# A change to a kernel

A Trainium2 kernel in Tile for eight cores. Each change is traced through the code before it is run; then its result is given, and at the end why.

## The inputs

From the reference program:

~~~python
D_MODEL = 2048
BATCH = 1
SEQ = 512
DEPTH = 2
CHUNK = 64
N_MEM = 256
N_EVEN = (DEPTH + 1) // 2
N_ODD = DEPTH // 2
EPS = 1e-6
A_HEADS = 8
A_HEAD_DIM = 128
A_WIDTH = A_HEADS * A_HEAD_DIM
A_CONV = 4
B_HEADS = 8
B_QK_DIM = 64
B_QK_WIDTH = B_HEADS * 2 * B_QK_DIM
B_V_DIM = 2 * B_QK_DIM
B_WIDTH = B_HEADS * B_V_DIM
Q_BLOCK = 128
ROPE_THETA = 10000.0
C_WIDTH = D_MODEL
C_CONV = 3
M_HEADS = 4
M_HEAD_DIM = 128
M_WIDTH = M_HEADS * M_HEAD_DIM
AB_SIZES = (3 * A_WIDTH, A_WIDTH, A_HEADS, A_HEADS, B_QK_WIDTH, B_QK_WIDTH, B_WIDTH, B_WIDTH)
AB_IN = 4 * A_WIDTH + 2 * A_HEADS + 2 * B_QK_WIDTH + 2 * B_WIDTH
AB_OUT = A_WIDTH + B_WIDTH
kernel_name = 'hybrid_gdn_diffattn_shortconv_trunk'
_drawn_inputs = setup_float32
def setup_float32(seed: int = 0) -> dict:
    key = jax.random.key(0)
    ks = jax.random.split(key, 22)
    f32 = jnp.float32
    def normal(k, shape, scale):
        return jax.random.normal(k, shape, f32) * scale
    def gain(k, shape):
        return 1.0 + normal(k, shape, 0.05)
    dt = jnp.exp(jax.random.uniform(ks[10], (N_EVEN, A_HEADS), f32, math.log(1e-3), math.log(1e-1)))
    return {
        'x': normal(ks[0], (BATCH, SEQ, D_MODEL), 1.0),
        'mem': normal(ks[1], (BATCH, N_MEM, D_MODEL), 1.0),
        'norm_pre': gain(ks[2], (DEPTH, D_MODEL)),
        'norm_post': gain(ks[3], (DEPTH, D_MODEL)),
        'xattn_norm_pre': gain(ks[4], (DEPTH, D_MODEL)),
        'xattn_norm_post': gain(ks[5], (DEPTH, D_MODEL)),
        'mem_norm': gain(ks[6], (DEPTH, D_MODEL)),
        'ab_w_in': normal(ks[7], (N_EVEN, D_MODEL, AB_IN), D_MODEL ** -0.5),
        'a_conv': normal(ks[8], (N_EVEN, A_CONV, 3 * A_WIDTH), A_CONV ** -0.5),
        'a_A_log': jnp.log(jax.random.uniform(ks[9], (N_EVEN, A_HEADS), f32, 1.0, 16.0)),
        'a_dt_bias': jnp.log(jnp.expm1(dt)),
        'a_out_norm': gain(ks[11], (N_EVEN, A_HEAD_DIM)),
        'b_lambda': normal(ks[12], (N_EVEN, 4, B_QK_DIM), 0.1),
        'b_out_norm': gain(ks[13], (N_EVEN, B_V_DIM)),
        'ab_w_out': normal(ks[14], (N_EVEN, AB_OUT, D_MODEL), AB_OUT ** -0.5),
        'c_w_in': normal(ks[15], (N_ODD, D_MODEL, 4 * C_WIDTH), D_MODEL ** -0.5),
        'c_conv': normal(ks[16], (N_ODD, C_CONV, C_WIDTH), C_CONV ** -0.5),
        'c_w_out': normal(ks[17], (N_ODD, C_WIDTH, D_MODEL), C_WIDTH ** -0.5),
        'm_w_q': normal(ks[18], (DEPTH, D_MODEL, 2 * M_WIDTH), D_MODEL ** -0.5),
        'm_w_kv': normal(ks[19], (DEPTH, D_MODEL, 2 * M_WIDTH), D_MODEL ** -0.5),
        'm_w_o': normal(ks[20], (DEPTH, M_WIDTH, D_MODEL), M_WIDTH ** -0.5),
    }
def setup_float32(seed=0):
    import zlib
    import numpy as np
    out = dict(_drawn_inputs(seed))
    spreads = {}
    factors = {}
    for name, (base, spread) in spreads.items():
        noise = np.random.default_rng([zlib.crc32(name.encode()), seed]).standard_normal(out[name].shape)
        drawn = base * np.exp(spread * noise) if base else spread * noise
        out[name] = jnp.asarray(drawn.astype(out[name].dtype))
    for name, factor in factors.items():
        out[name] = (out[name] * factor).astype(out[name].dtype)
    return out
def setup_inputs():
    return {k: jnp.asarray(v).astype(jnp.bfloat16) for k, v in setup_float32(0).items()}
~~~

## The kernel

This version passes the check below. Parts that the changes do not touch are left out, as marked.

~~~python
import math
import ml_dtypes
import numpy as np
import concourse.bass as bass
from concourse import mybir
BF = mybir.dt.bfloat16
F32 = mybir.dt.float32
ALU = mybir.AluOpType
ACT = mybir.ActivationFunctionType
AX = mybir.AxisListType
P = 128
T = 512
D = 2048
NM = 256
# ... lines 15 to 17 left out
GROUPS = [list(range(8))]
# ... lines 19 to 53 left out
    for lv in range(7):
        s = 1 << lv
        same = (i[:, None] // (2 * s)) == (i[None, :] // (2 * s))
# ... lines 57 to 72 left out
def kernel(tc, ins, outs):
    nc = tc.nc
    V, S, G, PE, SP = nc.vector, nc.scalar, nc.gpsimd, nc.tensor, nc.sync
# ... lines 76 to 82 left out
    def dram(nm):
        t = ins[nm]
        return t.tensor if hasattr(t, "tensor") else t
    with (
        tc.sbuf_pool(name="wp", bufs=1) as wp,
        tc.sbuf_pool(name="ap", bufs=1) as ap,
        tc.sbuf_pool(name="sp", bufs=2) as sp,
# ... lines 90 to 92 left out
    ):
        def gd(shape=None, dt=F32, name="gd"):
            return gdp.tile(shape or [P, T], dt, tag="gd", name=name)
        def pj(shape=None, dt=F32, name="pj"):
            return pjp.tile(shape or [P, T], dt, tag="pj", name=name)
        def st(shape=None, dt=F32, name="st"):
            return stp.tile(shape or [P, T], dt, tag="st", name=name)
        ipc = tc.sbuf_pool(name="ip", bufs=1)
        ip = ipc.__enter__()
        S.preload_act_table_set("natural_log_exp_and_others")
        h0g = ap.tile([P, 16, T], BF, tag="gat", bufs=2, name="h0g")
        xv = ins["x"][0].rearrange("(t p) f -> t p f", p=P)
        xt = [ip.tile([P, D], BF, name="xt%d" % t) for t in range(4)]
        idt = ap.tile([P, P], BF, name="idt")
        gx = ap.tile([P, 16], BF, name="gx")
        gm = ap.tile([P, 2, 16], BF, name="gm")
        gr = ip.tile([P, P], BF, name="gr")
        gr2 = ap.tile([P, P], BF, name="gr2")
        V.memset(gr[:], 0.0)
        V.memset(gr2[:], 0.0)
# ... lines 113 to 118 stand in the diff
                out=gr[4 * s : 4 * s + 4, :],
                in_=ins["a_conv"][0, :, bass.ds(pid * 128 + s * 1024, 128)],
            )
        SP.dma_start(out=xt[2][:], in_=xv[2])
        SP.dma_start(out=xt[3][:], in_=xv[3])
        ident = idt[:]
# ... lines 125 to 128 left out
        i2048 = ap.tile([P, P], BF, name="i2048")
# ... lines 130 to 139 left out
        segoff = dict(ka=1024, qa=0, va=2048, qb=4112, kb=4112 + 1024, vb=4112 + 2048, za=3072, zb=4112 + 3072)
        wseg = {}
        wbg = wp.tile([P, 16, 16], BF, name="wbg")
        def load_seg(t, a, s):
            SP.dma_start(out=t[:, :, a, :], in_=wv[:, :, bass.ds(pid * 128 + segoff[s], 128)])
            wseg[s] = t[:, :, a, :]
# ... lines 146 to 154 stand in the diff
        cb = ap.tile([P, cb_np.shape[1]], BF, name="cb")
        SP.dma_start(out=cb[:], in_=cb_dram[:, :])
        load_seg(wbig[1], 1, "qb")
        for nm, base in (("norm_post", 0), ("xattn_norm_pre", 4), ("xattn_norm_post", 8)):
            SP.dma_start(out=gr2[base : base + 4, :], in_=ins[nm].rearrange("l (a f) -> (l a) f", f=P))
        SP.dma_start(out=gr2[14:16, :], in_=ins["norm_pre"][1:2, bass.ds(pid * 256, 256)].rearrange("l (a f) -> (l a) f", f=P))
        SP.dma_start(out=gr2[20:21, :], in_=ins["a_out_norm"][:, :])
        SP.dma_start(out=gr2[21:22, :], in_=ins["b_out_norm"][:, :])
        SP.dma_start(out=gr2[64:70, :], in_=ins["c_conv"][0].rearrange("j (a f) -> (j a) f", f=P))
        load_seg(wbig[2], 0, "kb")
        xin = ap.tile([P, 4, 256], BF, name="xin")
        SP.dma_start(out=xin[:], in_=ins["x"][0].rearrange("(t p) f -> p t f", p=P)[:, :, bass.ds(pid * 256, 256)])
        load_seg(wbig[2], 1, "vb")
        lpb = ap.tile([P, 256], BF, name="lpb")
        SP.dma_start(out=lpb[:], in_=bass.AP(tensor=dram("b_lambda"), offset=0, ap=[[0, P], [1, 256]]))
        load_seg(wbig[3], 0, "za")
        load_seg(wbig[3], 1, "zb")
        SP.dma_start(out=gm[:], in_=ins["mem_norm"].rearrange("l (p k) -> p l k", k=16))
        mt = ap.tile([P, 2, 16 * NM], BF, tag="gat", bufs=2, name="mt")
        memT = mt[:, 0].rearrange("p (k t) -> p k t", k=16)
        xm = mt[:, 1].rearrange("p (t d) -> p t d", t=2)
        SP.dma_start(out=xm, in_=ins["mem"][0].rearrange("(t p) f -> p t f", p=P))
        wkv, wq, wo, wout = {}, {}, {}, {}
# ... lines 178 to 180 left out
        wout["ab"] = wp.tile([P, 16, 256], BF, name="wo_ab")
        SP.dma_start(out=wout["ab"][:], in_=ins["ab_w_out"][0].rearrange("(k p) c -> p k c", p=P))
        def load_q(l, pool):
            wq[l] = pool.tile([P, 16, 2, P], BF, name="wq%d" % l)
            wo[l] = pool.tile([P, 4, 256], BF, name="wo%d" % l)
            res = []
            for a in range(2):
                res.append(SP.dma_start(
                    out=wq[l][:, :, a, :],
                    in_=ins["m_w_q"][l].rearrange("(k p) c -> p k c", p=P)[:, :, bass.ds((pid // 2) * 128 + a * 512, 128)],
                ))
            res.append(SP.dma_start(out=wo[l][:], in_=ins["m_w_o"][l].rearrange("(k p) c -> p k c", p=P)))
            return res
# ... lines 194 to 199 left out
        def after(dma, other, why):
            tc.add_manual_dep(
                dma.ins, other.ins.name,
                mybir.DependencyInfo(mybir.DependencyClass.Sync, mybir.DependencyReason.DATA), reason=why,
            )
        def gather(dst, src, pat="R p f -> S p R f", stream=None):
            with tc.collective(replica_groups=GROUPS, shared_outs=[dst], sems=1, stream=stream) as cc:
                (recv,) = cc.sems
                cc.remote_dma_broadcast_einops(dst, src, remote_sem=recv, repeat=pat)
                cc.wait_inc(recv, 16, acquire=[dst])
        def rsqrt(out, in_, lnscale=None, scale=1.0):
            S.activation(out, in_, ACT.Ln, bias=kb_t[: out.shape[0], 0:1], scale=scale)
            S.activation(out, out, ACT.Exp, scale=-0.5, bias=kb_t[: out.shape[0], 1:2] if lnscale else 0.0)
        def silu(out, z, e):
            S.activation(e, z, ACT.Exp, scale=-1.0)
            V.tensor_scalar(e, e, 1e18, 1.0, ALU.min, ALU.add)
            S.activation(e, e, ACT.Ln)
            S.activation(e, e, ACT.Exp, scale=-1.0)
            V.tensor_tensor(out, z, e, ALU.mult)
        man = tc.manual_schedule(engines={mybir.EngineType.PE, mybir.EngineType.Activation, mybir.EngineType.DVE})
        man.__enter__()
        ss = ap.tile([P, 8], F32, name="ss")
        rt = ap.tile([P, 8], F32, name="rt")
# ... lines 223 to 247 stand in the diff
        def rowcast(name, r, n):
            b = sp.tile([P, 4, P], F32, tag="fa", name="rb_" + name)
            V.tensor_copy(b[:, :n, :], r.unsqueeze(2).to_broadcast([P, n, P]))
            ps = st(name="rps_" + name)
            for t in range(n):
                PE.matmul(ps[:, t * P : t * P + P], b[:, t, :], IDF, start=True, stop=True)
            o = ap.tile([P, n * P], F32, name="row_" + name)
            V.tensor_copy(o[:], ps[:, : n * P])
            return o
        gtb = ap.tile([P, P], BF, name="gtb")
        cdg = ap.tile([P, 18, P], BF, name="cdg")
# ... lines 259 to 261 left out
        def conv_diag(seg):
            V.tensor_tensor(
                cdg[:, 4 * seg : 4 * seg + 4, :], ident.unsqueeze(1).to_broadcast([P, 4, P]),
                gtb[:, 4 * seg : 4 * seg + 4].unsqueeze(2).to_broadcast([P, 4, P]), ALU.mult,
            )
# ... lines 267 to 269 left out
        xo = ap.tile([P, 2, 2, 256], F32, name="xo")
# ... lines 271 to 283 left out
        def gain(nm, l, ft):
            b = {"norm_post": 0, "xattn_norm_pre": 4, "xattn_norm_post": 8, "norm_pre": 12}[nm]
            c = b + 2 * l + ft
            return gt[:, c : c + 1]
        ipc.__exit__(None, None, None)
        gpc = tc.sbuf_pool(name="gp", bufs=1, reuse_waits="tile")
        gp = gpc.__enter__()
        todo, pending = [], []
# ... lines 292 to 294 left out
        live = set()
# ... lines 296 to 312 left out
        def step():
            for it in list(pending):
                if next(it, "end") == "end":
                    pending.remove(it)
# ... lines 317 to 330 left out
                e = sp.tile([P, T], F32, tag="th", name="th_" + s)
# ... lines 332 to 342 left out
                sq = sp.tile([P, T], BF, tag="sq", name="sq_" + s)
# ... lines 344 to 347 left out
                rn = sp.tile([P, T], F32, tag="fb", name="rn_" + s)
# ... lines 349 to 356 left out
            def run(ps):
                e = sp.tile([P, T], F32, tag="th", name="th_" + s)
                S.activation(e[:], ps[:], ACT.Exp, scale=-1.0)
                yield
                V.tensor_scalar(e[:], e[:], 1e18, 1.0, ALU.min, ALU.add)
                S.activation(e[:], e[:], ACT.Ln)
                S.activation(e[:], e[:], ACT.Exp, scale=-1.0)
                yield
                zs = gp.tile([P, T], BF, name="zs_" + s)
                V.tensor_tensor(zs[:], ps[:], e[:], ALU.mult)
                live.discard(s)
                zT[s] = zs
            return run
        rT = {}
        def st_rope(s):
            def run(ps):
# ... lines 373 to 378 left out
                t1 = sp.tile([P, T], BF, tag="t1", name="t1_" + s)
                G.tensor_tensor(t1[:], raw[:], C("cos"), ALU.mult)
                yield
                t2 = sp.tile([P, T], BF, tag="t2", name="t2_" + s)
# ... lines 383 to 402 left out
        queue("qb", st_rope("qb"))
        queue("kb", st_rope("kb"))
# ... lines 405 to 438 stand in the diff
        V.tensor_single_scalar(gs[:, 6, :], gs[:, 5, :], 1.0, ALU.add)
        beta = gp.tile([P, 4], F32, name="beta")
        V.reciprocal(beta[:], gs[:, 6, :])
        gb = sp.tile([P, 4, P], F32, tag="fb", name="gb")
# ... lines 443 to 449 stand in the diff
        drow = gd([P, 4, P], name="drow")
        for n in range(4):
            PE.matmul(drow[:, n, :], gb[:, n, :], U, start=True, stop=True)
# ... lines 453 to 476 stand in the diff
            PE.matmul(gps[:, n, :], kT[:, n * P : (n + 1) * P], kT[:, n * P : (n + 1) * P], start=True, stop=True)
# ... lines 478 to 480 left out
        S.activation(edec[:], dec[:, 0:4], ACT.Exp)
# ... lines 482 to 484 left out
        S.activation(er[:], drow[:], ACT.Exp)
# ... lines 486 to 488 left out
        S.activation(kds[:], dl[:], ACT.Exp)
        kbs = gp.tile([P, 4], F32, name="kbs")
# ... lines 491 to 497 stand in the diff
        N = gp.tile([P, 4, P], BF, name="N")
        S.copy(N[:], ntp[:])
        i4 = ident.unsqueeze(1).to_broadcast([P, 4, P])
# ... lines 501 to 514 left out
        omask(2, V)
# ... lines 516 to 522 stand in the diff
        lm = gp.tile([P, 6], F32, name="lm")
        NLAM = lm[:, 5:6]
        def lam_prep():
# ... lines 526 to 529 left out
            S.activation(lm[:, 2:4], lm[:, 0:2], ACT.Exp)
# ... lines 531 to 536 stand in the diff
            if lv == 6:
                own_shard()
            if lv == 4:
                ktp = st([P, 4, P], BF, name="ktp")
                for n in range(4):
                    PE.transpose(ktp[:, n, :], kT[:, n * P : (n + 1) * P], ident)
# ... lines 543 to 555 left out
        for lv in range(1, 7):
# ... lines 557 to 588 left out
        obt = gp.tile([P, T], F32, name="obt")
        def attn(qt):
# ... lines 591 to 608 left out
            dg = sp.tile([P, 2, P], BF, tag="dga", name="dga")
# ... lines 610 to 615 left out
            at = sp.tile([P, 4, P], BF, tag="at", name="at")
# ... lines 617 to 620 left out
            for kt in range(qt + 1):
                PE.matmul(obs[:], vb[:, kt, :], at[:, kt, :], start=kt == 0, stop=kt == qt)
            V.tensor_copy(obt[:, qt * P : qt * P + P], obs[:])
        v2 = sT["va"]
        rhs, kd, AT, qd = late["rhs"], late["kd"], late["AT"], late["qd"]
        vtp = st([P, 4, P], BF, name="vtp")
# ... lines 627 to 633 stand in the diff
            ups = gd([P, 2, 2, P], name="ups")
            for n in range(2):
                PE.matmul(ups[:, n, :, :], Pm[h][:, n, :], rhs[:, 2 * h + n, :, :], start=True, stop=True)
            if h:
# ... lines 638 to 644 stand in the diff
        S.copy(St[:, 0, :], sps[:])
        mps = gd([P, 2, P], name="mps")
# ... lines 647 to 649 left out
        for n in (1, 2):
            V.scalar_tensor_tensor(MT[:, n - 1, :], ident, cd[:, n : n + 1], mps[:, n - 1, :], ALU.mult, ALU.subtract)
        wps = gd([P, 4, P], name="wps")
        for n in range(4):
# ... lines 654 to 660 stand in the diff
            PE.matmul(sps[:], kd[:, n, :], uw[:, n, 0, :], start=True, stop=False)
            PE.matmul(sps[:], MT[:, n - 1, :], St[:, n - 1, :], start=False, stop=True)
            S.copy(St[:, n, :], sps[:])
            step()
        ops = gd([P, 4, P], name="ops")
# ... lines 666 to 669 left out
        oat = gp.tile([P, T], BF, name="oat")
        S.copy(oat[:], ops[:].rearrange("p n f -> p (n f)"))
        step()
        yg = ap.tile([P, 2, 2, 8, 256], BF, tag="gat", bufs=2, name="yg")
        def finish(i, H, o, z):
            q = slice(H * 256, H * 256 + 256)
            ops, zs = o[:, q], zT[z][:, q]
            sq = sp.tile([P, 256], BF, tag="sq", name="sqo%d" % i)
            S.activation(sq[:], ops, ACT.Square)
            yz = sp.tile([P, 256], BF, tag="yzf", name="yz%d" % i)
            V.scalar_tensor_tensor(yz[:], ops, gab[:, i : i + 1], zs, ALU.mult, ALU.mult)
            yield
            ps = st([P, 256], name="on%d" % i)
            PE.matmul(ps[:], i128[:], sq[:], start=True, stop=True)
            ro = sp.tile([P, 256], F32, tag="rof", name="ro%d" % i)
            rsqrt(ro[:], ps[:])
            yield
# ... lines 687 to 712 stand in the diff
        for l in range(2):
            G.tensor_tensor(wkv[l][:], wkv[l][:], gm[:, l, :].unsqueeze(2).to_broadcast([P, 16, P]), ALU.mult)
        for j in range(4):
            for t in range(2):
# ... lines 717 to 921 stand in the diff
~~~

## The check

Each version is built for the chip and then run in the instruction-level simulator with its race detector on. The run must end, and the outputs must be finite and agree with the reference within bounds. A version can fail by a data race, a semaphore race, a deadlock, NaN or inf, wrong values, a read of memory that it has not written, or a refusal by the build. The simulator fills memory that was never written with NaN and refuses most reads of bytes that still belong to an earlier tile. Tile gives a tile its slot at its first write; tiles of one tag take their slots in the order in which the code first writes them, while other ready work may be reordered; a deadlock over slots is found when the kernel is built.

## Change 1, to the kernel above

~~~diff
--- before.py
+++ after.py
@@ -113,6 +113,9 @@
         SP.dma_start(out=xt[0][:], in_=xv[0])
         SP.dma_start(out=idt[:], in_=id_dram[:, :])
         SP.dma_start(out=gx[:], in_=ins["norm_pre"][0].rearrange("(p k) -> p k", k=16))
+        agl = ap.tile([P, 2], BF, name="agl")
+        S.dma_start(out=agl[:, 0:1], in_=bass.AP(tensor=dram("a_A_log"), offset=0, ap=[[0, P], [1, 1]]))
+        S.dma_start(out=agl[:, 1:2], in_=bass.AP(tensor=dram("a_dt_bias"), offset=0, ap=[[0, P], [1, 1]]))
         SP.dma_start(out=xt[1][:], in_=xv[1])
         for s in range(3):
             SP.dma_start(
@@ -146,9 +149,6 @@
         wbig = [wp.tile([P, 16, 2, P], BF, tag="wbig", bufs=4, name="wab%d" % n) for n in range(4)]
         load_seg(wbig[0], 0, "ka")
         SP.dma_start(out=wbg[:], in_=wv[:, :, 4096:4112])
-        agl = ap.tile([P, 2], BF, name="agl")
-        SP.dma_start(out=agl[:, 0:1], in_=bass.AP(tensor=dram("a_A_log"), offset=0, ap=[[0, P], [1, 1]]))
-        SP.dma_start(out=agl[:, 1:2], in_=bass.AP(tensor=dram("a_dt_bias"), offset=0, ap=[[0, P], [1, 1]]))
         load_seg(wbig[0], 1, "qa")
         SP.dma_start(out=cf[:], in_=u_dram[:, :])
         load_seg(wbig[1], 0, "va")
@@ -223,25 +223,44 @@
         gxf = ap.tile([P, 4], F32, name="gxf")
         junk = ip.tile([P, D], BF, name="junk")
         junkv = ip.tile([P, D], BF, name="junkv")
+        lam = ap.tile([P, 10], F32, name="lam")
+        pv = nc.vector.partition_id()
         kt_a = [gd(name="xka%d" % j) for j in range(4)]
+        dgs = [ip.tile([P, P], BF, name="dg%d" % t) for t in range(4)]
+        def xstat(t):
+            rsqrt(rt[:, t : t + 1], ss[:, t : t + 1], scale=1.0 / D)
+        def xsq(t):
+            S.activation(junk[:], xt[t][:], ACT.Square, accum_out=ss[:, t : t + 1])
+        def xdiag(t):
+            V.tensor_scalar(dgs[t][:], ident, rt[:, t : t + 1], None, ALU.mult)
+        def xgroup(t, j):
+            tp = (pj if j % 2 else st)([P, 4, P], name="xtp")
+            for k in range(4):
+                PE.matmul(tp[:, k, :], xt[t][:, 4 * j + k :: 16], dgs[t][:], start=True, stop=True)
+            return tp
+        def xevac(t, j, tp):
+            V.tensor_tensor(
+                h0g[:, 4 * j : 4 * j + 4, t * P : t * P + P], tp[:],
+                gx[:, 4 * j : 4 * j + 4].unsqueeze(2).to_broadcast([P, 4, P]), ALU.mult,
+            )
+        S.activation(lam[:, 6:7], agl[:, 0:1], ACT.Exp)
+        xsq(0)
+        xstat(0)
+        xsq(2)
+        xdiag(0)
+        V.tensor_tensor_reduce(junkv[:], xt[1][:], xt[1][:], 1.0, 0.0, ALU.mult, ALU.add, ss[:, 1:2])
+        xstat(1)
+        xstat(2)
+        xsq(3)
+        xstat(3)
         for t in range(4):
-            if t == 0:
-                V.tensor_tensor_reduce(junkv[:], xt[t][:], xt[t][:], 1.0, 0.0, ALU.mult, ALU.add, ss[:, 0:1])
-            else:
-                S.activation(junk[:], xt[t][:], ACT.Square, accum_out=ss[:, t : t + 1])
-            rsqrt(rt[:, t : t + 1], ss[:, t : t + 1], scale=1.0 / D)
-            dg = ip.tile([P, P], BF, name="dg%d" % t)
-            V.tensor_scalar(dg[:], ident, rt[:, t : t + 1], None, ALU.mult)
+            tps = [xgroup(t, j) for j in range(3)]
             for k in range(4):
-                PE.matmul(kt_a[k][:, t * P : t * P + P], xt[t][:, 12 + k :: 16], dg[:], start=True, stop=True)
+                PE.matmul(kt_a[k][:, t * P : t * P + P], xt[t][:, 12 + k :: 16], dgs[t][:], start=True, stop=True)
             for j in range(3):
-                tp = (pj if j % 2 else st)([P, 4, P], name="xtp")
-                for k in range(4):
-                    PE.matmul(tp[:, k, :], xt[t][:, 4 * j + k :: 16], dg[:], start=True, stop=True)
-                V.tensor_tensor(
-                    h0g[:, 4 * j : 4 * j + 4, t * P : t * P + P], tp[:],
-                    gx[:, 4 * j : 4 * j + 4].unsqueeze(2).to_broadcast([P, 4, P]), ALU.mult,
-                )
+                xevac(t, j, tps[j])
+                if j == 0 and t < 3:
+                    xdiag(t + 1)
         V.tensor_copy(gxf[:], gx[:, 12:16])
         for k in range(4):
             S.activation(h0g[:, 12 + k, :], kt_a[k][:], ACT.Copy, scale=gxf[:, k : k + 1])
@@ -405,34 +424,38 @@
         queue("vb", st_vb)
         queue("za", st_gate("za"))
         queue("zb", st_gate("zb"))
+        dtb = gp.tile([P, 1], F32, name="dtb")
+        V.tensor_copy(dtb[:], agl[:, 1:2])
+        V.tensor_single_scalar(lam[:, 7:8], lam[:, 6:7], -1.0, ALU.mult)
+        NEGA = lam[:, 7:8]
         fill(16)
         step()
+        conv_diag(0)
         bgp = st([P, 4, 16], name="bgp")
-        for t in range(4):
+        def bg(t):
             for k in range(16):
                 PE.matmul(bgp[:, t, :], h0g[:, k, t * P : t * P + P], wbg[:, k, :], start=k == 0, stop=k == 15)
+        bg(0)
+        bg(1)
         step()
-        conv_diag(0)
-        lam = gp.tile([P, 10], F32, name="lam")
-        S.activation(lam[:, 6:7], agl[:, 0:1], ACT.Exp)
+        bg(2)
+        bg(3)
         bga = gp.tile([P, 4, 16], F32, name="bga")
         V.tensor_copy(bga[:], bgp[:])
-        V.tensor_single_scalar(lam[:, 7:8], lam[:, 6:7], -1.0, ALU.mult)
-        NEGA = lam[:, 7:8]
-        dtb = gp.tile([P, 1], F32, name="dtb")
-        V.tensor_copy(dtb[:], agl[:, 1:2])
-        pv = nc.vector.partition_id()
         bt = gp.tile([P, 4], F32, name="bt")
         gt4 = gp.tile([P, 4], F32, name="gt4")
+        V.tensor_copy(gt4[:].unsqueeze(2), bga[:, :, bass.ds(pv + 8, 1)])
         V.tensor_copy(bt[:].unsqueeze(2), bga[:, :, bass.ds(pv, 1)])
-        V.tensor_copy(gt4[:].unsqueeze(2), bga[:, :, bass.ds(pv + 8, 1)])
         gs = gp.tile([P, 8, 4], F32, name="gs")
         V.tensor_scalar(gs[:, 0, :], gt4[:], dtb[:], None, ALU.add)
+        step()
+        fill(16)
         S.activation(gs[:, 1, :], gs[:, 0, :], ACT.Abs)
         S.activation(gs[:, 2, :], gs[:, 1, :], ACT.Exp, scale=-1.0)
         S.activation(gs[:, 3, :], gs[:, 2, :], ACT.Ln, bias=1.0)
         S.activation(gs[:, 5, :], bt[:], ACT.Exp, scale=-1.0)
-        step()
+        ka_it, qa_it = pending
+        next(ka_it)
         V.scalar_tensor_tensor(gs[:, 4, :], gs[:, 0, :], 0.0, gs[:, 3, :], ALU.max, ALU.add)
         gl = gp.tile([P, 4], F32, name="gl")
         V.tensor_scalar(gl[:], gs[:, 4, :], NEGA, None, ALU.mult)
@@ -443,7 +466,7 @@
         V.tensor_copy(gb[:], gl[:].unsqueeze(2).to_broadcast([P, 4, P]))
         bb = gp.tile([P, 4, P], BF, name="bb")
         V.tensor_copy(bb[:], beta[:].unsqueeze(2).to_broadcast([P, 4, P]))
-        fill(8)
+        next(ka_it)
         dps = st([P, 8], name="dps")
         PE.matmul(dps[:, 0:4], U, gl[:], start=True, stop=True)
         PE.matmul(dps[:, 4:8], onef[:], gl[:], start=True, stop=True)
@@ -453,24 +476,21 @@
         brow = gd([P, 4, P], name="brow")
         for n in range(4):
             PE.matmul(brow[:, n, :], bb[:, n, :], ident, start=True, stop=True)
-        step()
-        conv_diag(2)
+        next(qa_it)
         dec = gp.tile([P, 8], F32, name="dec")
         V.tensor_copy(dec[:], dps[:])
-        fill(7)
-        step()
         dd = sp.tile([P, 4, P], F32, tag="fa", name="dd")
         for n in range(4):
             V.tensor_scalar(dd[:, n, :], drow[:, n, :], dec[:, n : n + 1], 0.0, ALU.subtract, ALU.min)
-        step()
-        fill(1)
-        step()
         gam = gp.tile([P, 4, P], BF, name="gam")
         S.activation(gam[:], dd[:], ACT.Exp)
+        next(ka_it, None)
+        pending.remove(ka_it)
         gbt = gp.tile([P, 4, P], BF, name="gbt")
         V.tensor_tensor(gbt[:], brow[:], gam[:], ALU.mult)
         gbm = gp.tile([P, 4, P], BF, name="gbm")
         V.tensor_tensor(gbm[:], gbt[:], v4("strict4"), ALU.mult)
+        fill(4)
         kT = nT["ka"]
         gps = gd([P, 4, P], name="gps")
         for n in range(4):
@@ -491,7 +511,7 @@
         V.tensor_tensor(kbs[:], beta[:], edec[:], ALU.mult)
         gim = gp.tile([P, 4, P], BF, name="gim")
         G.tensor_tensor(gim[:], gam[:], v4("incl4"), ALU.mult)
-        fill(2)
+        fill(3)
         ntp = st([P, 4, P], BF, name="ntp")
         for n in range(4):
             PE.transpose(ntp[:, n, :], M[:, n, :], ident)
@@ -516,7 +536,7 @@
         for lv in (3, 4, 5, 6):
             omask(lv, G)
         step()
-        fill(8)
+        fill(2)
         Pm = [P0[:, 0:2, :], P0[:, 2:4, :]]
         Qm = [Q0[:, 0:2, :], Q0[:, 2:4, :]]
         late = {}
@@ -531,6 +551,8 @@
             V.tensor_tensor(lm[:, 4:5], lm[:, 2:3], lm[:, 3:4], ALU.subtract)
             V.tensor_scalar(lm[:, 5:6], lm[:, 4:5], LAM_INIT0, -1.0, ALU.add, ALU.mult)
         def extra(lv):
+            if lv == 1:
+                conv_diag(2)
             if lv == 3:
                 late_gains()
                 lam_prep()
@@ -627,7 +649,12 @@
         for n in range(4):
             PE.transpose(vtp[:, n, :], v2[:, n * P : (n + 1) * P], ident)
         V.tensor_tensor(rhs[:, :, 0, :], vtp[:], beta[:].unsqueeze(2).to_broadcast([P, 4, P]), ALU.mult)
-        step()
+        at = [iter(attn(qt)) for qt in range(4)]
+        def go(*its):
+            for it in its:
+                next(it, None)
+            step()
+        go()
         fill(4)
         uw = gp.tile([P, 4, 2, P], BF, name="uw")
         for h in range(2):
@@ -638,7 +665,7 @@
                 V.tensor_copy(uw[:, 2:4, :, :], ups[:])
             else:
                 S.copy(uw[:, 0:2, :, :], ups[:])
-        fill(4)
+        fill(8)
         St = gp.tile([P, 3, P], BF, name="St")
         sps = gd([P, P], name="sps")
         PE.matmul(sps[:], kd[:, 0, :], uw[:, 0, 0, :], start=True, stop=True)
@@ -654,7 +681,7 @@
             PE.matmul(wps[:, n, :], uw[:, n, 1, :], AT[:, n, :], start=True, stop=True)
         QW = gp.tile([P, 4, P], BF, name="QW")
         V.tensor_tensor(QW[:], qd[:], wps[:], ALU.subtract)
-        step()
+        go()
         for n in (1, 2):
             fill(3)
             sps = gd([P, P], name="sps")
@@ -687,26 +714,27 @@
             y = sp.tile([P, 256], BF, tag="yf%d" % i, name="y%d" % i)
             V.tensor_tensor(y[:], yz[:], ro[:], ALU.mult)
             gather(yg[:, H, i], y[:], stream="y%d" % i)
-        while todo:
+        fa = [iter(finish(0, H, oat, "za")) for H in range(2)]
+        fb = [iter(finish(1, H, obt, "zb")) for H in range(2)]
+        while len(todo) > 1:
+            go()
             fill(6)
-            step()
-        at = [iter(attn(qt)) for qt in range(4)]
-        def go(*its):
-            for it in its:
-                next(it, None)
-            step()
+        fill(4)
         go(at[0])
+        fill(4)
         go(at[1])
+        fill(4)
+        go(at[0])
+        fill(8)
+        go(at[2], at[1], at[0])
+        go(fa[0])
+        go(at[1])
+        go(fa[0], at[3])
+        go(at[2], fa[0], fa[1])
         while pending:
             step()
-        fa = [iter(finish(0, H, oat, "za")) for H in range(2)]
-        fb = [iter(finish(1, H, obt, "zb")) for H in range(2)]
-        go(fa[0], at[0])
-        go(at[2], fa[0], at[0])
-        go(at[1], fa[0], fa[1])
-        go(at[3], fa[1], at[1])
         go(fb[0], fa[1], at[2])
-        go(fb[0], at[3], at[2])
+        go(at[3], fb[0], fa[1])
         go(fb[0], at[3])
         for n in range(3):
             go(fb[1])
@@ -717,205 +745,297 @@
                 tp = st([P, 4, P], BF, name="mtp")
                 for k in range(4):
                     PE.transpose(tp[:, k, :], xm[:, t, 4 * j + k :: 16], ident)
-                if t:
-                    V.tensor_copy(memT[:, 4 * j : 4 * j + 4, t * P : t * P + P], tp[:])
-                else:
-                    S.copy(memT[:, 4 * j : 4 * j + 4, t * P : t * P + P], tp[:])
-        junk2 = wbig[0][:, 0:8].rearrange("p k a c -> p (k a c)")
-        junk3 = wbig[1][:, 0:8].rearrange("p k a c -> p (k a c)")
-        V.tensor_tensor_reduce(junk2, xm[:, 0, :], xm[:, 0, :], 1.0, 0.0, ALU.mult, ALU.add, ss[:, 4:5])
-        S.activation(junk3, xm[:, 1, :], ACT.Square, accum_out=ss[:, 5:6])
-        rsqrt(rt[:, 4:6], ss[:, 4:6], scale=1.0 / D)
-        rm = rowcast("m", rt[:, 4:6], 2)[:]
+                (V.tensor_copy if t else S.copy)(memT[:, 4 * j : 4 * j + 4, t * P : t * P + P], tp[:])
         kmem, vmem = {}, {}
         hm_v = nc.vector.partition_id() // 2
-        V.tensor_tensor(
-            cdg[:, 12:18, :], ident.unsqueeze(1).to_broadcast([P, 6, P]),
-            gtb[:, 64:70].unsqueeze(2).to_broadcast([P, 6, P]), ALU.mult,
-        )
-        def mem_kv(l):
+        half_pe = nc.tensor.partition_id() % 2
+        half_v = nc.vector.partition_id() % 2
+        for l in range(2):
+            kmem[l] = ap.tile([P, NM], BF, name="kmem%d" % l)
+            vmem[l] = ap.tile([P, 2, P], BF, name="vmem%d" % l)
+        gg = ap.tile([P, 8], F32, name="gg")
+        seq = [("norm_post", 0, "xattn_norm_pre", 0), ("xattn_norm_post", 0, "norm_pre", 1), ("norm_post", 1, "xattn_norm_pre", 1)]
+        for n, (pn, pl, qn, ql) in enumerate(seq):
+            for f in range(2):
+                V.tensor_tensor(gg[:, 2 * n + f : 2 * n + f + 1], gain(pn, pl, f), gain(qn, ql, f), ALU.mult)
+        gpc.__exit__(None, None, None)
+        lpc = tc.sbuf_pool(name="lp", bufs=1, reuse_waits="tile")
+        lp = lpc.__enter__()
+        def mem_stat():
+            jt = [sp.tile([P, 1024], BF, tag="fa", name="jt%d" % n) for n in range(2)]
+            for n in range(4):
+                t, h = n // 2, n % 2
+                q = xm[:, t, h * 1024 : h * 1024 + 1024]
+                if t:
+                    V.tensor_tensor_reduce(jt[1][:], q, q, 1.0, 0.0, ALU.mult, ALU.add, ss[:, 4 + n : 5 + n])
+                else:
+                    S.activation(jt[0][:], q, ACT.Square, accum_out=ss[:, 4 + n : 5 + n])
+            for t in range(2):
+                V.tensor_tensor(rt[:, 6 + t : 7 + t], ss[:, 4 + 2 * t : 5 + 2 * t], ss[:, 5 + 2 * t : 6 + 2 * t], ALU.add)
+            rsqrt(rt[:, 4:6], rt[:, 6:8], scale=1.0 / D)
+            return rowcast("m", rt[:, 4:6], 2)[:]
+        def mem_kv(l, rm):
             kps = gd([P, NM], name="kvp")
             for k in range(16):
                 PE.matmul(kps[:], wkv[l][:, k, :], memT[:, k, :], start=k == 0, stop=k == 15)
-            kvb = gp.tile([P, NM], BF, name="kvb%d" % l)
+            kvb = lp.tile([P, NM], BF, name="kvb%d" % l)
             V.tensor_tensor(kvb[:], kps[:], rm, ALU.mult)
-            kvg = gp.tile([P, 8, NM], BF, tag="kvg", name="kvg%d" % l)
+            kvg = lp.tile([P, 8, NM], BF, tag="kvg", name="kvg%d" % l)
             gather(kvg[:], kvb[:], stream="kv")
-            kmem[l] = ap.tile([P, NM], BF, name="kmem%d" % l)
-            vmem[l] = ap.tile([P, 2, P], BF, name="vmem%d" % l)
-            vT = gp.tile([P, NM], BF, name="vT%d" % l)
-            def select():
-                V.tensor_copy(kmem[l][:].unsqueeze(1), kvg[:, bass.ds(hm_v, 1), :])
-                V.tensor_copy(vT[:].unsqueeze(1), kvg[:, bass.ds(hm_v + 4, 1), :])
-                tp = st([P, 2, P], BF, name="vtp2")
-                for t in range(2):
-                    PE.transpose(tp[:, t, :], vT[:, t * P : t * P + P], ident)
-                S.copy(vmem[l][:], tp[:])
-            return select
-        sel0 = mem_kv(0)
-        man.__exit__(None, None, None)
-        sel0()
-        mem_kv(1)()
-        gpc.__exit__(None, None, None)
-        lpc = tc.sbuf_pool(name="lp", bufs=1, reuse_waits="tile")
-        lp = lpc.__enter__()
-        lp2 = lp
-        def stat(cc, sem, name, sq, dst):
-            ps = st(name="st_" + name)
+            return kvg
+        def mem_select(l, kvg):
+            vT = lp.tile([P, NM], BF, name="vT%d" % l)
+            V.tensor_copy(kmem[l][:].unsqueeze(1), kvg[:, bass.ds(hm_v, 1), :])
+            V.tensor_copy(vT[:].unsqueeze(1), kvg[:, bass.ds(hm_v + 4, 1), :])
+            tp = gd([P, 2, P], BF, name="vtp2")
+            for t in range(2):
+                PE.transpose(tp[:, t, :], vT[:, t * P : t * P + P], ident)
+            S.copy(vmem[l][:], tp[:])
+        def stat_row(name, sq):
+            ps = st([P, 256], name="st_" + name)
             for f in range(2):
                 PE.matmul(ps[0:1, 0:256], one[:, 0:1], sq[:, f, :], start=f == 0, stop=f == 1)
             row = sp.tile([1, 256], BF, tag="srow", name="row_" + name)
             V.tensor_copy(row[:], ps[0:1, 0:256])
-            cc.remote_dma_broadcast_einops(dst[:], row[:], remote_sem=sem, repeat="R p f -> S (R p) f")
-            cc.wait_inc(sem, 16, acquire=[dst[:]])
+            return row
+        def stat_total(name, dst):
+            ps = st([P, 256], name="tot_" + name)
             out = lp.tile([P, 256], F32, tag="rr", bufs=4, name="r_" + name)
-            PE.matmul(ps[:, 256:512], i2048[0:8, :], dst[:], start=True, stop=True)
-            rsqrt(out[:], ps[:, 256:512])
+            PE.matmul(ps[:], i2048[0:8, :], dst[:], start=True, stop=True)
+            rsqrt(out[:], ps[:])
             return out
-        def boundary(name, H, ps, gpost, gnext, buf):
-            sq = sp.tile([P, 2, 256], BF, tag="sq", name="sq_" + name)
+        ROWS = "R p f -> S (R p) f"
+        res = {}
+        def boundary(key, n, H, gpost, gnext, buf):
+            ps = res["y", H]
+            sq = sp.tile([P, 2, 256], BF, tag="sq", name="sq_" + key)
             S.activation(sq[:], ps[:], ACT.Square)
-            yz = lp.tile([P, 2, 256], F32, tag="yz", bufs=2, name="yz_" + name)
+            row = stat_row("s" + key, sq)
+            sd = lp.tile([8, 256], BF, tag="sd", bufs=4, name="sd_" + key)
+            gather(sd[:], row[:], ROWS, stream="s%d" % H)
+            ygn = lp.tile([P, 2, 256], BF, tag="ygn", bufs=2, name="ygn_" + key)
+            xgn = lp.tile([P, 2, 256], BF, tag="xgn", bufs=2, name="xgn_" + key)
             for f in range(2):
-                V.tensor_scalar(yz[:, f, :], ps[:, f, :], gpost(f), None, ALU.mult)
-            sd = [lp.tile([8, 256], BF, tag="sd", bufs=4, name="sd%d_%s" % (n, name)) for n in range(2)]
-            shared = [sd[0][:]] if buf is None else [sd[0][:], sd[1][:], buf[:, H].rearrange("p r f t -> p r (f t)")]
-            with tc.collective(replica_groups=GROUPS, shared_outs=shared, sems=len(shared), stream="h%d" % H) as cc:
-                s = stat(cc, cc.sems[0], "s" + name, sq, sd[0])
-                V.tensor_tensor(yz[:], yz[:], s[:].unsqueeze(1).to_broadcast([P, 2, 256]), ALU.mult)
-                V.tensor_tensor(xo[:, H], xo[:, H], yz[:], ALU.add)
-                if buf is None:
-                    return None
-                xs = lp.tile([P, 2, 256], BF, tag="xs", bufs=2, name="xs_" + name)
+                gc = gpost(f) if buf is None else gg[:, 2 * n + f : 2 * n + f + 1]
+                V.tensor_scalar(ygn[:, f, :], ps[:, f, :], gc, None, ALU.mult)
+            if buf is not None:
                 for f in range(2):
-                    V.tensor_scalar(xs[:, f, :], xo[:, H, f, :], gnext(f), None, ALU.mult)
-                cc.remote_dma_broadcast_einops(shared[2], xs[:].rearrange("p f t -> p (f t)"), remote_sem=cc.sems[1], repeat="R p f -> S p R f")
-                cc.wait_inc(cc.sems[1], 16, acquire=[shared[2]])
-                sq2 = sp.tile([P, 2, 256], BF, tag="sq", name="sr_" + name)
-                S.activation(sq2[:], xo[:, H], ACT.Square)
-                return stat(cc, cc.sems[2], "r" + name, sq2, sd[1])
-        half_pe = nc.tensor.partition_id() % 2
-        half_v = nc.vector.partition_id() % 2
+                    V.tensor_scalar(xgn[:, f, :], xo[:, H, f, :], gnext(f), None, ALU.mult)
+            yield
+            s = stat_total("s" + key, sd)
+            sb = s[:].unsqueeze(1).to_broadcast([P, 2, 256])
+            xs = lp.tile([P, 2, 256], BF, tag="xs", bufs=2, name="xs_" + key)
+            if buf is None:
+                t2 = lp.tile([P, 2, 256], F32, tag="yz", bufs=2, name="t2_" + key)
+                V.tensor_tensor(t2[:], ygn[:], sb, ALU.mult)
+                V.tensor_tensor(xs[:], t2[:], xo[:, H], ALU.add)
+                res["x", H] = xs
+                return
+            t1 = ygn
+            V.tensor_tensor(t1[:], ygn[:], sb, ALU.mult)
+            V.tensor_tensor(xs[:], t1[:], xgn[:], ALU.add)
+            gather(buf[:, H].rearrange("p r f t -> p r (f t)"), xs[:].rearrange("p f t -> p (f t)"), stream="x%d" % H)
+            yz = lp.tile([P, 2, 256], F32, tag="yz", bufs=2, name="yz_" + key)
+            for f in range(2):
+                V.scalar_tensor_tensor(yz[:, f, :], ps[:, f, :], gpost(f), s[:], ALU.mult, ALU.mult)
+            V.tensor_tensor(xo[:, H], xo[:, H], yz[:], ALU.add)
+            sq2 = sp.tile([P, 2, 256], BF, tag="sq", name="sr_" + key)
+            S.activation(sq2[:], xo[:, H], ACT.Square)
+            row = stat_row("r" + key, sq2)
+            sd = lp.tile([8, 256], BF, tag="sd", bufs=4, name="sr_" + key)
+            gather(sd[:], row[:], ROWS, stream="r%d" % H)
+            res["r", H] = lambda: stat_total("r" + key, sd)
         def gbuf(name):
             return ap.tile([P, 2, 8, 2, 256], BF, tag="gat", bufs=2, name=name)
-        def xattn(l, xg, r, H):
+        def xattn(l, xg, H):
             qz = gd([P, 2, P], name="qz")
-            for a in range(2):
-                for k in range(16):
-                    rr, f = k // 2, k % 2
-                    PE.matmul(qz[:, a, :], wq[l][:, k, a, :], xg[:, H, rr, f, bass.ds(half_pe * 128, 128)], start=k == 0, stop=k == 15)
+            def qproj(a, ks):
+                for k in ks:
+                    PE.matmul(qz[:, a, :], wq[l][:, k, a, :], xg[:, H, k // 2, k % 2, bass.ds(half_pe * 128, 128)], start=k == 0, stop=k == 15)
+            r = res["r", H]()
             rh = r[:, bass.ds(half_v * 128, 128)]
+            qproj(0, range(16))
             qq = sp.tile([P, P], BF, tag="qq", name="qq")
             V.tensor_tensor(qq[:], qz[:, 0, :], rh, ALU.mult)
-            z = sp.tile([P, P], BF, tag="zx", name="zx")
-            V.tensor_tensor(z[:], qz[:, 1, :], rh, ALU.mult)
+            zq = gd([P, P], name="zq")
+            for k in range(16):
+                PE.matmul(zq[:], wq[l][:, k, 1, :], xg[:, H, k // 2, k % 2, bass.ds(half_pe * 128, 128)], start=k == 0, stop=k == 15)
+                if k == 7:
+                    ps = gd([P, NM], name="sx")
+                    PE.matmul(ps[:], qq[:], kmem[l][:], start=True, stop=True)
             sc = 128.0**-0.5
-            ps = gd([P, NM], name="sx")
-            PE.matmul(ps[:], qq[:], kmem[l][:], start=True, stop=True)
             mx = sp.tile([P, 4], F32, tag="mxx", name="mxx")
             V.reduce_max(mx[:, 0:1], ps[:], axis=AX.X)
             V.tensor_single_scalar(mx[:, 1:2], mx[:, 0:1], -sc, ALU.mult)
             pr = sp.tile([P, NM], BF, tag="prx", name="prx")
             S.activation(pr[:], ps[:], ACT.Exp, bias=mx[:, 1:2], scale=sc, accum_out=mx[:, 2:3])
+            z = sp.tile([P, P], BF, tag="zx", name="zx")
+            V.tensor_tensor(z[:], zq[:], rh, ALU.mult)
             V.reciprocal(mx[:, 3:4], mx[:, 2:3])
             V.tensor_scalar(pr[:], pr[:], mx[:, 3:4], None, ALU.mult)
+            th = sp.tile([P, P], F32, tag="thx", name="thx")
+            S.activation(th[:], z[:], ACT.Exp, scale=-1.0)
             tp = gd([P, 2, P], BF, name="ptx")
             for m in range(2):
                 PE.transpose(tp[:, m, :], pr[:, m * P : (m + 1) * P], ident)
+            V.tensor_scalar(th[:], th[:], 1e18, 1.0, ALU.min, ALU.add)
             at = sp.tile([P, 2, P], BF, tag="atx", name="atx")
             V.tensor_copy(at[:], tp[:])
-            th = sp.tile([P, P], F32, tag="thx", name="thx")
+            S.activation(th[:], th[:], ACT.Ln)
+            S.activation(th[:], th[:], ACT.Exp, scale=-1.0)
             zs = sp.tile([P, P], BF, tag="zsx", name="zsx")
-            silu(zs[:], z[:], th[:])
+            V.tensor_tensor(zs[:], z[:], th[:], ALU.mult)
             ops = gd([P, P], name="ox")
             for m in range(2):
                 PE.matmul(ops[:], vmem[l][:, m, :], at[:, m, :], start=m == 0, stop=m == 1)
             ox = sp.tile([P, P], BF, tag="oxs", name="oxs")
             V.tensor_tensor(ox[:], ops[:], zs[:], ALU.mult)
             og = lp.tile([P, 8, P], BF, tag="og", bufs=2, name="og")
-            gather(og[:], ox[:], stream="h%d" % H)
+            gather(og[:], ox[:], stream="o%d" % H)
+            yield
             po = pj([P, 2, 256], name="po")
             for c in range(2):
                 for h in range(4):
                     PE.matmul(po[:, c, :], wo[l][:, h, c * P : (c + 1) * P], og[:, 2 * h : 2 * h + 2, :].rearrange("p a f -> p (a f)"), start=h == 0, stop=h == 3)
-            return po
-        xg0 = gbuf("xg_x0")
-        r_x0, po0 = [], []
-        for H in range(2):
+            res["y", H] = po
+        def run(it):
+            next(it, None)
+        def gains(post, lp_, pre, lq):
+            return (lambda f: gain(post, lp_, f)), (lambda f: gain(pre, lq, f))
+        def w_out0(H):
             ps = pj([P, 2, 256], name="yo")
-            for i2 in (0, 1):
+            for i2 in range(2):
                 for c in range(2):
                     for r in range(8):
-                        src = yg[:, H, i2, r, :]
-                        PE.matmul(ps[:, c, :], wout["ab"][:, i2 * 8 + r, c * P : (c + 1) * P], src, start=i2 == 0 and r == 0 and c == 0, stop=i2 == 1 and r == 7 and c == 1)
-            r_x0.append(boundary("a0%d" % H, H, ps, lambda f: gain("norm_post", 0, f), lambda f: gain("xattn_norm_pre", 0, f), xg0))
-        for H in range(2):
-            po0.append(xattn(0, xg0, r_x0[H], H))
+                        PE.matmul(ps[:, c, :], wout["ab"][:, i2 * 8 + r, c * P : (c + 1) * P], yg[:, H, i2, r, :], start=i2 == 0 and r == 0 and c == 0, stop=i2 == 1 and r == 7 and c == 1)
+            res["y", H] = ps
+        xg0 = gbuf("xg_x0")
+        w_out0(0)
+        b0 = [boundary("a00", 0, 0, *gains("norm_post", 0, "xattn_norm_pre", 0), xg0), boundary("a01", 0, 1, *gains("norm_post", 0, "xattn_norm_pre", 0), xg0)]
+        run(b0[0])
+        w_out0(1)
+        run(b0[1])
+        run(b0[0])
+        rm = mem_stat()
+        run(b0[1])
+        kvg = mem_kv(0, rm)
+        mem_select(0, kvg)
+        x0 = [xattn(0, xg0, H) for H in range(2)]
+        run(x0[0])
+        run(x0[1])
         wc = {}
         cv = ins["c_w_in"][0].rearrange("(k p) c -> p k c", p=P)
         for s in (2, 0, 1, 3):
             wc[s] = wp.tile([P, 16, 256], BF, tag="wbig", bufs=4, name="wc%d" % s)
             SP.dma_start(out=wc[s][:], in_=cv[:, :, bass.ds(pid * 256 + s * 2048, 256)])
-        wout["c"] = lp.tile([P, 16, 256], BF, name="wo_c")
-        SP.dma_start(out=wout["c"][:], in_=ins["c_w_out"][0].rearrange("(k p) c -> p k c", p=P))
-        load_q(1, lp)
         xgc = gbuf("xg_c")
-        r_c = [boundary("x0%d" % H, H, po0[H], lambda f: gain("xattn_norm_post", 0, f), lambda f: gain("norm_pre", 1, f), xgc) for H in range(2)]
+        b1 = [boundary("x0%d" % H, 1, H, *gains("xattn_norm_post", 0, "norm_pre", 1), xgc) for H in range(2)]
+        run(x0[0])
+        run(b1[0])
+        run(x0[1])
+        run(b1[1])
+        run(b1[0])
+        kvg = mem_kv(1, rm)
+        run(b1[1])
+        mem_select(1, kvg)
+        cdg2 = lp.tile([P, 6, P], BF, name="cdg2")
+        V.tensor_tensor(
+            cdg2[:], ident.unsqueeze(1).to_broadcast([P, 6, P]),
+            gtb[:, 64:70].unsqueeze(2).to_broadcast([P, 6, P]), ALU.mult,
+        )
         ycg = gbuf("ycg")
         cu = lp.tile([P, 2, 2 + T], BF, name="cu")
         V.memset(cu[:, :, 0:2], 0.0)
-        for H in range(2):
-            r1 = r_c[H][:].unsqueeze(1).to_broadcast([P, 2, 256])
-            r1q = lp.tile([P, 256], F32, tag="r1q", bufs=2, name="r1q")
-            V.tensor_tensor(r1q[:], r_c[H][:], r_c[H][:], ALU.mult)
+        late_dma = []
+        def conv(H):
             pc = {}
-            for s in (2, 0, 1, 3):
+            def group(s):
                 pc[s] = gd([P, 2, 256], name="pc%d" % s)
                 for c in range(2):
                     for k in range(16):
-                        PE.matmul(pc[s][:, c, :], wc[s][:, k, c * P : c * P + P], xgc[:, H, k // 2, k % 2, :], start=k == 0, stop=k == 15)
+                        mm = PE.matmul(pc[s][:, c, :], wc[s][:, k, c * P : c * P + P], xgc[:, H, k // 2, k % 2, :], start=k == 0, stop=k == 15)
+                return mm
+            group(2)
+            yield
+            mm = group(0)
+            late_dma.append(mm)
+            r = res["r", H]()
+            r1 = r[:].unsqueeze(1).to_broadcast([P, 2, 256])
+            r1q = lp.tile([P, 256], F32, tag="r1q", bufs=2, name="r1q")
+            V.tensor_tensor(r1q[:], r[:], r[:], ALU.mult)
             cr = sp.tile([P, 2, 256], F32, tag="fa", name="cr")
             V.tensor_tensor(cr[:], pc[2][:], r1q[:].unsqueeze(1).to_broadcast([P, 2, 256]), ALU.mult)
             V.tensor_tensor(cu[:, :, 2 + H * 256 : 258 + H * 256], pc[0][:], cr[:], ALU.mult)
-            ps = pj([P, 2, 256], name="ccv")
-            for c in range(2):
-                for j in range(3):
-                    PE.matmul(ps[:, c, :], cdg[:, 12 + 2 * j + c, :], cu[:, c, H * 256 + j : H * 256 + j + 256], start=j == 0, stop=j == 2)
-            br = sp.tile([P, 2, 256], F32, tag="fb", name="br")
-            V.tensor_tensor(br[:], pc[1][:], r1, ALU.mult)
-            V.tensor_tensor(br[:], ps[:], br[:], ALU.mult)
+            yield
+            group(3)
             z = sp.tile([P, 2, 256], BF, tag="aa", name="zc")
             V.tensor_tensor(z[:], pc[3][:], r1, ALU.mult)
             th = sp.tile([P, 2, 256], F32, tag="th", name="thc")
             zs = sp.tile([P, 2, 256], BF, tag="raw", name="zsc")
             silu(zs[:], z[:], th[:])
+            zr = sp.tile([P, 2, 256], BF, tag="t2", name="zr")
+            V.tensor_tensor(zr[:], zs[:], r1, ALU.mult)
+            yield
+            group(1)
+            ps = pj([P, 2, 256], name="ccv")
+            for c in range(2):
+                for j in range(3):
+                    PE.matmul(ps[:, c, :], cdg2[:, 2 * j + c, :], cu[:, c, H * 256 + j : H * 256 + j + 256], start=j == 0, stop=j == 2)
+            br = sp.tile([P, 2, 256], F32, tag="fb", name="br")
+            V.tensor_tensor(br[:], pc[1][:], zr[:], ALU.mult)
             yc = sp.tile([P, 2, 256], BF, tag="t1", name="yc")
-            V.tensor_tensor(yc[:], br[:], zs[:], ALU.mult)
-            gather(ycg[:, H].rearrange("p r f t -> p r (f t)"), yc[:].rearrange("p f t -> p (f t)"), stream="h%d" % H)
-        xg1 = gbuf("xg_x1")
-        r_x1, po1 = [], []
-        for H in range(2):
+            V.tensor_tensor(yc[:], ps[:], br[:], ALU.mult)
+            gather(ycg[:, H].rearrange("p r f t -> p r (f t)"), yc[:].rearrange("p f t -> p (f t)"), stream="c%d" % H)
+        cg = [conv(H) for H in range(2)]
+        for n in range(4):
+            run(cg[0])
+        wout["c"] = lp.tile([P, 16, 256], BF, name="wo_c")
+        wl = [SP.dma_start(out=wout["c"][:], in_=ins["c_w_out"][0].rearrange("(k p) c -> p k c", p=P))]
+        wl += load_q(1, lp)
+        for d in wl:
+            after(d, late_dma[0], "behind the exchanges of the layer before")
+        def w_out1(H):
             ps = pj([P, 2, 256], name="yo1")
             for c in range(2):
                 for k in range(16):
                     PE.matmul(ps[:, c, :], wout["c"][:, k, c * P : (c + 1) * P], ycg[:, H, k // 2, k % 2, :], start=k == 0, stop=k == 15)
-            r_x1.append(boundary("a1%d" % H, H, ps, lambda f: gain("norm_post", 1, f), lambda f: gain("xattn_norm_pre", 1, f), xg1))
-        for H in range(2):
-            po1.append(xattn(1, xg1, r_x1[H], H))
+            res["y", H] = ps
+        xg1 = gbuf("xg_x1")
+        b2 = [boundary("a1%d" % H, 2, H, *gains("norm_post", 1, "xattn_norm_pre", 1), xg1) for H in range(2)]
+        x1 = [xattn(1, xg1, H) for H in range(2)]
+        b3 = [boundary("x1%d" % H, 3, H, *gains("xattn_norm_post", 1, "norm_pre", 1), None) for H in range(2)]
+        run(cg[1])
+        run(cg[1])
+        w_out1(0)
+        run(b2[0])
+        run(cg[1])
+        run(cg[1])
+        run(b2[0])
+        w_out1(1)
+        run(b2[1])
+        run(x1[0])
+        run(b2[1])
+        run(x1[0])
+        run(b3[0])
+        run(x1[1])
         ogf = ap.tile([P, 2, 2, 8, 256], BF, tag="gat", bufs=2, name="ogf")
-        for H in range(2):
-            boundary("x1%d" % H, H, po1[H], lambda f: gain("xattn_norm_post", 1, f), None, None)
-            xb = lp.tile([P, 2, 256], BF, tag="xs", bufs=2, name="xb")
-            V.tensor_copy(xb[:], xo[:, H])
+        def output(H):
+            run(b3[H])
+            xb = res["x", H]
             tp = gd([P, 2, 2, P], BF, name="otp2")
             for t in range(2):
                 for f in range(2):
                     PE.transpose(tp[:, t, f, :], xb[:, f, t * P : (t + 1) * P], ident)
             oo = sp.tile([P, 2, 256], BF, tag="t2", name="oo")
             V.tensor_copy(oo[:], tp[:].rearrange("p t f c -> p t (f c)"))
-            gather(ogf[:, H], oo[:], "R p t f -> S p t R f", stream="h%d" % H)
+            gather(ogf[:, H], oo[:], "R p t f -> S p t R f", stream="x%d" % H)
             SP.dma_start(
                 out=outs[0][0, H * 256 : H * 256 + 256, :].rearrange("(t p) f -> p t f", p=P),
                 in_=ogf[:, H].rearrange("p t r f -> p t (r f)"),
             )
+        output(0)
+        run(x1[1])
+        run(b3[1])
+        output(1)
+        man.__exit__(None, None, None)
         lpc.__exit__(None, None, None)
~~~

### Trace

1. The diff in order, without judgement.
 - `agl` loads move from SP to the ACT queue and earlier.
 - `lam` moves to `ap`; `pv` moves up; the x statistics split into `xstat/xsq/xdiag/xgroup/xevac`, with tags `st`, `pj` and `gd`.
 - `bg` is split. `ka_it, qa_it = pending` drives two generators by hand.
 - `conv_diag(2)` moves into `extra(1)`; several `fill` counts change.
 - Attention and `finish` generators are reordered.
 - `gp` closes before the memory statistics; `kvb`, `kvg`, `vT` go to `lp`. `gg` is new.
 - `boundary`, `xattn` and `conv` become generators; streams `s/x/r/o/c` replace `h`; `late_dma` gates SP loads.
 - `man.__exit__` moves to the end, so PE, ACT and DVE keep program order throughout.

2. x statistics: can PE, ACT and DVE wait in a ring? ACT runs sq0, stat0, sq2, stat1, stat2, sq3, stat3. stat1 needs the DVE reduce of `xt[1]`, which follows `xdiag(0)`, which needs only stat0. For each t, `tps` takes st, pj, st; `kt_a` holds four `gd` tiles. At t=1 the first `xgroup` waits for `xevac(0, 0)`, and DVE then does `xdiag(1)`, which needs stat1, before the other evacuations. At t=3 no further `xdiag` is issued. `ss[:, 0:4]` and `rt[:, 0:4]` are all written before use. No ring.

3. `agl` and `lam`: who writes first? Both columns of `agl` are loaded before `S.activation(lam[:, 6:7], agl[:, 0:1], ACT.Exp)`; `lam[:, 7:8]` is made before `NEGA` is read; `dtb` before `gs`. `ap` outlives them. The ACT queue may issue a plain DMA by the Trainium skill's DMA page (HWDGE on SP and ACT). Closed.

4. `ka_it, qa_it = pending` needs exactly two entries. `fill(16)` then three `step()` calls advance the first item; the second `fill(16)` adds the next. Three further `next` calls finish `ka`, six in all, before `kT = nT["ka"]`. The generator's yields are left out. The last `next` has a default; nothing printed contradicts the count.

5. Is `cdg[8:12]` written before the va convolution? Before the level loop the fills add 16+16+4+3+2 = 41, so 9 of the third item's 16 if a unit is one step of an item, and its convolution cannot have started. Formerly the figure was 42. The lines of the loop that call `extra` and `fill` are left out; `extra(1)` belongs to its first trip, which begins with seven units still due. No printed line has a reader ahead of it.

6. Attention order. Old and new each give every `at[qt]` three advances. New: at0 at its own call, again, then in the triple; at1 its own, triple, `go(at[1])`; at2 triple, with fa, with fb; at3 with fa0, with fb0, last. `at` and `dga` have two slots; in the triple at1's second part precedes at0's third, so two `at` tiles are live. `fb[0]` reads `obt[:, 0:256]` after at0 and at1 have ended; `fb[1]` starts after at3's last. `zT["za"]`: za has three parts; steps after `go(at[0])`, `go(at[1])`, `go(at[0])` run them before `go(fa[0])`. After the `while len(todo) > 1` loop, 4+4+4+8 = 20 units cover the last item's 16, so `h0g` is no longer read when `yg` is first written.

7. The `gat` tag, two slots, is the serious suspicion: does `xg0` have to take the slot of `mt`, which `mem_kv(1)` still reads? First writes run mt, h0g, yg, xg0, xgc, ycg, xg1, ogf. `yg` gets h0g's slot. `w_out0(1)`, the last reader of `yg`, precedes the second `run(b0[0])`, where `xg0` is first written, so yg's slot frees. The allocator takes slots from a free pool, so `xg0` need not wait for `mt`. `xgc` is first written after both `xattn(0)` first parts, the last readers of `xg0`. Then `mem_kv(1, rm)` finishes `mt`, and `ycg` takes that slot. `xg1` comes after `cg[1]`'s fourth run, the last read of `xgc`; `ogf` after `w_out1(1)`, the last read of `ycg`. A strictly rotating allocator would ring here; a free pool does not.

8. PSUM. `ps = res["y", H]` now lives until `boundary`'s second part. pj: yo(0), yo(1) live together, both released before `po`. Later: yo1(0) and `ccv` for H=1 together, two; then yo1(1) and po after b2[0] ended. At least two slots serve all. `gd`: `qz`, `zq`, `sx` live together, three of four. The `sx` matmul inside zq's accumulation is another tile, hence another bank, so its `start` clears nothing of zq.

9. Other slots and values. `sd`: s0, s1, r0, r1 fill four, each read before its slot returns. `rr`: conv's r is consumed by `zr` and `r1q` before four more totals. `fa`: `jt` is 1024 bf16 = 2048 bytes, as [P,4,P] F32. `ss[:, 4:8]` and `rt[:, 4:8]` fit eight columns. `gg[2n+f]` matches `seq` for n=0,1,2. Algebra: xs = y·gpost·gnext·s + x·gnext, the old xs, and `yz` gives y·gpost·s into `xo`. The last boundary adds y·gpost·s to `xo`. `br` folds r1 through `zr` once. `cdg2[2j+c]` matches `gtb[64+2j+c]`. The closure over `sd` sees the r tile. Every DVE operation has at most one PSUM input.

10. Manual dependency: the late SP loads wait on conv(0)'s `group(0)` matmul, which needs `wc` and `xgc` only; their readers come later. No cycle. New streams order nothing that the tile waits leave open: each `gather` names its destination in `shared_outs` and acquires it.

11. Space: `lp` grows by about 12 KB (kvb, kvg, vT 6 KB; ygn, xgn 4 KB; cdg2 1.5 KB), while `gp` loses kvb, kvg and vT. The full sum is left out. `rm` lies in `ap`, `zT`, `oat` and `obt` are not read after `gp` closes.

12. Weighed: the riskiest new access is the write of `xg0` and `xgc` while `mt` is alive, closed by `w_out0(1)` before the second `run(b0[0])`. The hidden generator yields, the level loop and the space total remain as risk. The forecast is a pass.

Verdict before the run: it passes the check (chance of passing: 73 in 100).

### Result

The version passed the check.

## Why change 1 passed

A near version deadlocked:

~~~text
concourse.bass_interp.DeadlockException: Deadlock detected!
Tile rps_m_1436 (needed by I-1437, InstMatmult from kernel.py::272) is waiting for a slot of tag 'st' of pool 'st' (bufs=2); all of that tag's slots are held by st_ra00_1413, st_sa01_1378.
If the tiles on a line above must be live at the same time, raise bufs= for their tag or give some of them another tag.
Core 0, ins I-1438, InstMatmult from kernel.py::272 deadlocked waiting for instruction I-1437, InstMatmult from kernel.py::272 to start in instruction I-1438
Core 0, ins I-1440, InstTensorCopy from kernel.py::274 deadlocked waiting for instruction I-1437, InstMatmult from kernel.py::272 to complete in instruction I-1440
[cut]
~~~

From that version to this one:

~~~diff
--- before.py
+++ after.py
@@ -793,14 +793,15 @@
             S.copy(vmem[l][:], tp[:])
         def stat_row(name, sq):
-            ps = st(name="st_" + name)
+            ps = st([P, 256], name="st_" + name)
             for f in range(2):
                 PE.matmul(ps[0:1, 0:256], one[:, 0:1], sq[:, f, :], start=f == 0, stop=f == 1)
             row = sp.tile([1, 256], BF, tag="srow", name="row_" + name)
             V.tensor_copy(row[:], ps[0:1, 0:256])
-            return row, ps
-        def stat_total(name, dst, ps):
+            return row
+        def stat_total(name, dst):
+            ps = st([P, 256], name="tot_" + name)
             out = lp.tile([P, 256], F32, tag="rr", bufs=4, name="r_" + name)
-            PE.matmul(ps[:, 256:512], i2048[0:8, :], dst[:], start=True, stop=True)
-            rsqrt(out[:], ps[:, 256:512])
+            PE.matmul(ps[:], i2048[0:8, :], dst[:], start=True, stop=True)
+            rsqrt(out[:], ps[:])
             return out
         ROWS = "R p f -> S (R p) f"
@@ -810,5 +811,5 @@
             sq = sp.tile([P, 2, 256], BF, tag="sq", name="sq_" + key)
             S.activation(sq[:], ps[:], ACT.Square)
-            row, pt = stat_row("s" + key, sq)
+            row = stat_row("s" + key, sq)
             sd = lp.tile([8, 256], BF, tag="sd", bufs=4, name="sd_" + key)
             gather(sd[:], row[:], ROWS, stream="s%d" % H)
@@ -822,5 +823,5 @@
                     V.tensor_scalar(xgn[:, f, :], xo[:, H, f, :], gnext(f), None, ALU.mult)
             yield
-            s = stat_total("s" + key, sd, pt)
+            s = stat_total("s" + key, sd)
             sb = s[:].unsqueeze(1).to_broadcast([P, 2, 256])
             xs = lp.tile([P, 2, 256], BF, tag="xs", bufs=2, name="xs_" + key)
@@ -841,8 +842,8 @@
             sq2 = sp.tile([P, 2, 256], BF, tag="sq", name="sr_" + key)
             S.activation(sq2[:], xo[:, H], ACT.Square)
-            row, pt = stat_row("r" + key, sq2)
+            row = stat_row("r" + key, sq2)
             sd = lp.tile([8, 256], BF, tag="sd", bufs=4, name="sr_" + key)
             gather(sd[:], row[:], ROWS, stream="r%d" % H)
-            res["r", H] = lambda: stat_total("r" + key, sd, pt)
+            res["r", H] = lambda: stat_total("r" + key, sd)
         def gbuf(name):
             return ap.tile([P, 2, 8, 2, 256], BF, tag="gat", bufs=2, name=name)
~~~

The place that could most easily have broken is tag `st`, which has two slots (`bufs=2` in the message), now that `boundary` is a generator that pauses at its `yield`.

In the near version `stat_row` returned its tile and `stat_total` read the other half of it later. The printed order is `run(b0[1])`, `run(b0[0])`, `rm = mem_stat()`, `run(b0[1])`. At `mem_stat`, `st_sa01` therefore waited for `b0[1]`'s second part, and `st_ra00`, opened by `b0[0]`'s second part, waited for `res["r", H]()` in `xattn`. `rowcast` then asked for `rps_m`; the message names these two as holders of all the tag's slots. PE, ACT and DVE keep program order under `manual_schedule`, so the releasing instructions stand behind the blocked matmul.

The passing version ends the first tile at `V.tensor_copy(row[:], ps[0:1, 0:256])` and takes a fresh one in `stat_total`, last read by the `Ln` of `rsqrt`. No `st` tile of these functions crosses a `yield`. In the earlier kernel `stat` also kept one tile across the exchange, but ran straight through to its `rsqrt`, with no other `st` request between. The rule, that a slot returns only after its tile's last accessor, comes from the message and the code.

On a chip. No chip run of this version is shown, and a pass in the simulator leaves that open.

The trace in hindsight. One claim of step 8 is false, though harmless: `qz` is last read where `qq` is made, and the `sx` matmul reads `qq`, so `qz` and `sx` are not live together and its count of three `gd` tiles is one too high. The deciding place was missed: step 8 counts `pj` and `gd` but never `st`, although step 2 had used that tag for the x statistics, and step 12 ranks the `gat` slots as the riskiest access. The sums 41, 42 and 20 of steps 5 and 6 are right on recount. Steps 4 and 5 and the two-live claim of step 6 rest on left-out yields or loop lines, and the sum in step 11 is partial. The pass settles for the checker that the two-entry unpack, the fills and the space hold, and that `xg0` needs no slot still held by `mt`.

To carry over. When straight code becomes generators under a fixed engine order, list for each PSUM tag the tiles still unread at every `yield`, and compare that count plus the next request with the tag's slots.
